# A change to a kernel

A Trainium2 kernel in Tile. Each change is traced through the code before it is run; then its result is given, and at the end why.

## The inputs

From the reference program:

~~~python
D_MODEL = 1024
BATCH = 1
SEQ = 1024
DEPTH = 1
CHUNK = 64
EPS = 1e-6
CONV_CH = D_MODEL
CONV_WIDTH = 31
SGU_CH = D_MODEL
SGU_GROUPS = 8
SGU_GROUP_CH = SGU_CH // SGU_GROUPS
SGU_BLOCK = 128
IN_WIDTH = 2 * CONV_CH + 2 * SGU_CH + 2 * D_MODEL
PEER_HEADS = 8
PEER_N_KEYS = 128
PEER_N_EXPERTS = PEER_N_KEYS * PEER_N_KEYS
PEER_TOPK = 16
PEER_D_KEY = 256
PEER_D_HALF = PEER_D_KEY // 2
PEER_TOKEN_BLOCK = 128
kernel_name = "hybrid_conv_sgu_peer_adaln_block"
_drawn_inputs = setup_inputs
def setup_inputs(seed: int = 0) -> dict:
    key = jax.random.key(seed)
    ks = jax.random.split(key, 24)
    f32 = jnp.float32
    L, D = DEPTH, D_MODEL
    def nrm(k, shape, scale):
        return jax.random.normal(k, shape, f32) * scale
    return {
        "x": nrm(ks[0], (BATCH, SEQ, D), 1.0),
        "c": nrm(ks[1], (BATCH, D), 1.0),
        "w_ada": nrm(ks[2], (L, D, 6 * D), 0.5 * D ** -0.5),
        "b_ada": nrm(ks[3], (L, 6 * D), 0.01),
        "g_norm1": 1.0 + nrm(ks[4], (L, D), 0.02),
        "w_in": nrm(ks[5], (L, D, IN_WIDTH), D ** -0.5),
        "conv_dw_w": nrm(ks[6], (L, CONV_WIDTH, CONV_CH), CONV_WIDTH ** -0.5),
        "conv_dw_b": nrm(ks[7], (L, CONV_CH), 0.01),
        "conv_ln_g": 1.0 + nrm(ks[8], (L, CONV_CH), 0.02),
        "conv_ln_b": nrm(ks[9], (L, CONV_CH), 0.01),
        "w_conv_out": nrm(ks[10], (L, CONV_CH, D), CONV_CH ** -0.5),
        "sgu_ln_g": 1.0 + nrm(ks[11], (L, SGU_CH), 0.02),
        "sgu_ln_b": nrm(ks[12], (L, SGU_CH), 0.01),
        "w_spatial": nrm(ks[13], (L, SGU_GROUPS, SGU_BLOCK, SGU_BLOCK), SGU_BLOCK ** -0.5),
        "b_spatial": 1.0 + nrm(ks[14], (L, SGU_GROUPS, SGU_BLOCK), 0.02),
        "w_sgu_out": nrm(ks[15], (L, SGU_CH, D), SGU_CH ** -0.5),
        "w_out": nrm(ks[16], (L, D, D), D ** -0.5),
        "g_norm2": 1.0 + nrm(ks[17], (L, D), 0.02),
        "w_query": nrm(ks[18], (L, D, PEER_HEADS * PEER_D_KEY), D ** -0.5),
        "sub_keys": nrm(ks[19], (L, PEER_HEADS, 2, PEER_N_KEYS, PEER_D_HALF), PEER_D_HALF ** -0.5),
        "expert_u": nrm(ks[20], (L, PEER_N_EXPERTS, D), D ** -0.5),
        "expert_v": nrm(ks[21], (L, PEER_N_EXPERTS, D), 1.0),
        "g_final": 1.0 + nrm(ks[22], (D,), 0.02),
    }
def setup_inputs(seed=0):
    import zlib
    import numpy as np
    out = dict(_drawn_inputs(seed))
    spreads = {}
    factors = {'g_norm1': 3.98,
     'conv_dw_b': 64.0,
     'conv_ln_g': 200.0,
     'conv_ln_b': 200.0,
     'sgu_ln_g': 99.017,
     'sgu_ln_b': 200.0,
     'b_spatial': 85.835,
     'g_final': 22.046,
     'g_norm2': 46.895}
    for name, (base, spread) in spreads.items():
        noise = np.random.default_rng([zlib.crc32(name.encode()), seed]).standard_normal(out[name].shape)
        drawn = base * np.exp(spread * noise) if base else spread * noise
        out[name] = jnp.asarray(drawn.astype(out[name].dtype))
    for name, factor in factors.items():
        out[name] = (out[name] * factor).astype(out[name].dtype)
    return out
~~~

## The kernel

This version passes the check below. Parts that the changes do not touch are left out, as marked.

~~~python
from contextlib import ExitStack
import concourse.bass as bass
import concourse.tile as tile
from concourse import mybir
from concourse.masks import make_identity
F32 = mybir.dt.float32
F32R = mybir.dt.float32r
BF16 = mybir.dt.bfloat16
I32 = mybir.dt.int32
U32 = mybir.dt.uint32
AF = mybir.ActivationFunctionType
OP = mybir.AluOpType
AX = mybir.AxisListType
P = 128
D = 1024
J = D // P
T = 1024
EPS = 1e-6
CW = 31
H = 8
K = 16
NEG = -3.0e38
NDT = 5
NA = T // P - NDT
# ... lines 25 to 42 stand in the diff
LEAD = 1.0
DLEAD = 0.3
DLAG = 1.0
def size(ap):
    n = 1
    for s in ap.shape[1:]:
        n *= s
    return n
class Plan:
    LAT = {"pe": 0.62, "dve": 0.15, "act": 0.16, "pool": 0.08, "dma": 0.9}
    def __init__(self, nc):
        self.nc = nc
        self.t = {"pe": 0.0, "dve": 0.0, "act": 0.0, "pool": 0.0, "dma": 0.0, "sp": 0.0}
        self.regs, self.rings = {}, {}
        self.bg, self.tasks, self.epoch = [], [], 0
        self.table = 0
        self.lead = LEAD
        self.late = False
    @property
    def now(self):
        return self.t["pe"]
    def _rec(self, ap):
        tl = ap.tensor
        r = self.regs.get(ap.name)
        if r is None:
            base = 0.0
            tag = getattr(tl, "tag", None)
            if tag is not None:
                ring = self.rings.setdefault(tag, [])
                ring.append(ap.name)
                nb = tl.tag_meta.bufs
                if len(ring) > nb:
                    o = self.regs[ring.pop(0)]
                    base = max([o[0]] + [t for d in o[1:] for t in d.values()])
            r = self.regs[ap.name] = (base, {}, {})
# ... lines 78 to 87 left out
    def ready(self, ap, eng=None, write=False):
        base, w, r = self._rec(ap)
        lo, hi = self._span(ap)
        t = base
        for d in ((w, r) if write else (w,)):
            for (a, b, e), x in d.items():
                if x > t and a < hi and lo < b and not (e == eng and (write or e == "pe")):
                    t = x
        return t
    def op(self, eng, cost, outs, ins):
        t = self.t[eng]
        who = "dma" if eng == "sp" else eng
        for ap in ins:
            t = max(t, self.ready(ap, eng))
        for ap in outs:
            t = max(t, self.ready(ap, who, True))
        self.t[eng] = end = t + cost
        if eng == "sp":
            self.t["dma"] = end = max(end + 0.65, self.t["dma"]) + self.xfer
            eng = "dma"
        x = end + self.LAT[eng]
        for ap in ins:
            r = self._rec(ap)[2]
            r[self._span(ap) + (eng,)] = x
        for ap in outs:
            _, w, r = self._rec(ap)
            lo, hi = self._span(ap)
            for d in (w, r):
                for k in [k for k in d if lo <= k[0] and k[1] <= hi]:
                    del d[k]
            w[(lo, hi, eng)] = x
        return x
    def mm(self, ps, w, x, start, stop):
# ... lines 121 to 131 stand in the diff
        return self.op("pe", 0.11, [ps], [x])
    def _v(self, outs, ins, n, f=1.0):
        return self.op("dve", (n * f + 139) / 960, outs, ins)
    def tt(self, out, a, b, op, f=1.0):
        self.nc.vector.tensor_tensor(out=out, in0=a, in1=b, op=op)
        return self._v([out], [a, b], size(out), f)
    def ts(self, out, a, s1, s2, op0, op1=None, f=0.5):
        if op1 is None:
            self.nc.vector.tensor_scalar(out, a, s1, s2, op0=op0)
        else:
            self.nc.vector.tensor_scalar(out, a, s1, s2, op0=op0, op1=op1)
        aps = [s for s in (s1, s2) if hasattr(s, "tensor")]
        return self.op("dve", (size(out) * f + 139) / 960 + 0.061 * len(aps), [out], [a] + aps)
    def stt(self, out, a, s, b, op0, op1, accum_out=None):
        kw = {} if accum_out is None else {"accum_out": accum_out}
        self.nc.vector.scalar_tensor_tensor(out, a, s, b, op0=op0, op1=op1, **kw)
        aps = [s] if hasattr(s, "tensor") else []
        return self.op("dve", (size(out) + 139) / 960 + 0.061 * len(aps), [out] + list(kw.values()), [a, b] + aps)
# ... lines 150 to 155 left out
    def reduce(self, out, x, axis=AX.X):
        self.nc.vector.tensor_reduce(out=out, in_=x, op=OP.add, axis=axis)
        return self._v([out], [x], size(x))
    def act(self, out, a, func, accum_out=None, **kw):
# ... lines 160 to 165 left out
        load = sets.get(func, self.table) != self.table
        self.table = sets.get(func, self.table)
        return self.op("act", (size(out) + 112) / 1200 + 0.093 * len(aps) + 1.3 * load,
                       [out] + ([] if accum_out is None else [accum_out]), [a] + aps)
    def acopy(self, out, a):
        self.nc.scalar.copy(out, a)
        return self.op("act", (size(out) + 112) / 1200, [out], [a])
    def ew(self, out, a, b, op):
        return self.tt(out, a, b, op)
    def sub(self, out, a, b):
        return self.tt(out, a, b, OP.subtract)
    def split(self, hi, lo, x):
        yield self.ready(x)
# ... lines 179 to 185 stand in the diff
            w[k] = self.t["dma"] + self.LAT["dma"]
    def store(self, out, src):
        if not self.late:
            return self.load(out, src)
        self.nc.gpsimd.dma_start(out, src)
        x = self.op("pool", 1.0, [], [src])
        self.t["dma"] = x = max(x + 0.65, self.t["dma"]) + size(src) * 4 * src.shape[0] / 360e3
# ... lines 193 to 199 stand in the diff
    def add(self, gen, urgent=False, free=False):
        g = [gen, 0.0, False, -1 if free else 0 if urgent else 1]
        self.bg.append(g)
        return g
    def task(self, gen):
        g = [gen, 0.0, True, self.epoch]
        self.tasks.append(g)
        self.step(g)
        return g
    def step(self, g):
        if not self.alive(g) or g[0].gi_running:
            return
        r = next(g[0], "end")
        if r == "end":
            (self.tasks if g[2] else self.bg).remove(g)
        else:
            g[1] = r or 0.0
    def tick(self):
        go = True
        while go:
            go = False
            now = max(self.now, self.t["dve"])
            for g in list(self.tasks):
                if g[1] <= now:
                    go = True
                    self.step(g)
            for g in sorted(self.bg, key=lambda g: g[3]):
                if g[1] <= self.now and (g[3] < 0 or self.t["dve"] <= self.now + self.lead):
                    self.step(g)
                    go = True
                    if self.alive(g):
                        self.bg.remove(g)
                        self.bg.append(g)
                    break
    def alive(self, g):
        return g in (self.tasks if g[2] else self.bg)
    def drain(self, gs, also=()):
        while any(self.alive(g) for g in gs):
            before = dict(self.t)
            for g in sorted((g for g in (*gs, *also) if self.alive(g)), key=lambda g: g[1]):
                self.step(g)
                for x in list(self.tasks):
                    if x[1] <= self.t["dve"] and self.alive(x):
                        self.step(x)
            if before == self.t:
                rest = [x for x in self.tasks if x not in gs and not x[0].gi_running]
                if rest:
                    self.step(min(rest, key=lambda g: g[1]))
    def flush(self, age=0):
        self.drain([g for g in self.tasks if g[3] <= self.epoch - age and g[3] >= 0])
def build(ctx, tc, I, O):
    nc = tc.nc
    out = O["out"]
    pl = Plan(nc)
    ctx.enter_context(tc.manual_schedule())
    dram = ctx.enter_context(tc.tile_pool(name="dram", bufs=1, space=bass.MemoryType.DRAM))
    rows_d = dram.tile([4, D], F32, name="rows_d")
    h1_d = dram.tile([T, D], F32, name="h1_d")
# ... lines 258 to 264 stand in the diff
    ident = cst.tile([P, P], F32, name="ident")
    make_identity(nc, ident)
    eps = cst.tile([P, 1], F32, name="eps")
    nc.vector.memset(eps, EPS)
# ... lines 269 to 276 stand in the diff
        vals = rp.tile([P, H, 2, K], F32, name="vals", tag="vals")
        idx = rp.tile([P, H, 2, K], U32, name="idx", tag="idx")
        def top16(*rows):
            for lo in (0, 8):
                o = slice(lo, lo + 8)
                for v, ix, x in rows:
                    nc.vector.max(out=v[:, o], in_=x)
                    pl._v([v[:, o]], [x], size(x))
                for v, ix, x in rows:
                    nc.vector.max_index(out=ix[:, o], in_max=v[:, o], in_values=x)
# ... lines 287 to 291 left out
        scs = []
        def fetch(q):
            while (t, q) not in stored:
                yield pl.now + 1.0
            sc = rp.tile([P, 4, P], F32, name="sc", tag="sc", bufs=2)
            pl.load(sc, sc_d[t * P:(t + 1) * P, q * 512:(q + 1) * 512].rearrange("t (a b) -> t a b", a=4))
            scs.append(sc)
        yield from fetch(0)
        yield from fetch(1)
        for q in range(4):
            sc = scs[q]
            yield pl.ready(sc)
            for a in (0, 2):
                h = (q * 4 + a) // 2
                top16(*[(vals[:, h, p, :], idx[:, h, p, :], sc[:, a + p, :]) for p in range(2)])
                yield
            if q < 2:
                yield from fetch(q + 2)
        idb = rp.tile([P, H, 2, K], BF16, name="idb", tag="idb")
        pl.vcopy(idb, idx)
        cand = rp.tile([P, H, 64], F32, name="cand", tag="sc", bufs=2)
        s1, s2 = vals[:, :, 0, :], vals[:, :, 1, :]
        for o, r0, nr, w in ((0, 0, 1, 16), (16, 1, 3, 8), (40, 4, 4, 4), (56, 8, 8, 1)):
            shp = [P, H, nr, w]
# ... lines 316 to 324 left out
        gate, i1f, i2f = dst
# ... lines 326 to 328 left out
        r2 = rp.tile([P, H, K], F32, name="r2", tag="r2")
        pl.ts(ta, pos, 3, None, OP.logical_shift_right)
        pl.ts(tb, pos, 2, None, OP.logical_shift_right)
        pl.stt(r1, tb, -5.0, ta, OP.add, OP.max)
        pl.stt(r1, pos, -47.0, r1, OP.add, OP.max)
        pl.ts(r1, r1, 1.0, -1.0, OP.max, OP.add)
        t2 = rp.tile([P, H, K], F32, name="t2", tag="ta")
        pl.ts(r2, r1, 8.0, 8.0, OP.mult, OP.add)
        pl.stt(r2, r1, 16.0, r2, OP.mult, OP.min)
        pl.ts(t2, r1, 4.0, 24.0, OP.mult, OP.add)
        pl.tt(r2, r2, t2, OP.min)
        pl.stt(r2, r1, 48.0, r2, OP.add, OP.min)
        pl.tt(r2, pos, r2, OP.subtract)
        yield
        for p, r, o in ((0, r1, i1f), (1, r2, i2f)):
            rb = rp.tile([P, H, K], BF16, name="rb", tag="tb")
            pl.vcopy(rb, r)
            shp = [P, H // 2, K, K]
            for q in range(2):
                hs = slice(q * H // 2, (q + 1) * H // 2)
                oh = rp.tile(shp, BF16, name="oh", tag="sc", bufs=2)
                pl.tt(oh, rb[:, hs, :].unsqueeze(2).to_broadcast(shp),
                      io16.unsqueeze(1).to_broadcast(shp), OP.is_equal, 0.5)
                pl.tt(oh, oh, idb[:, hs, p, :].unsqueeze(3).to_broadcast(shp), OP.mult)
                yield
                for n in (8, 4, 2):
                    pl.tt(oh[:, :, :n, :], oh[:, :, :n, :], oh[:, :, n:2 * n, :], OP.add, 0.5)
                pl.tt(o.rearrange("p (h k) -> p h k", h=H)[:, hs, :], oh[:, :, 0, :], oh[:, :, 1, :], OP.add)
                yield
        m = rp.tile([P, H], F32, name="m", tag="m")
        pl.vcopy(m, s[:, :, 0])
        f = pl.tt(s, s, m.unsqueeze(2).to_broadcast([P, H, K]), OP.subtract)
        yield f
        f = pl.act(s, s, AF.Exp)
        yield f
        z = rp.tile([P, H], F32, name="z", tag="zs")
# ... lines 365 to 460 stand in the diff
    ap = fctx.enter_context(tc.tile_pool(name="ap", bufs=1))
# ... lines 462 to 471 stand in the diff
        t_ = fc.tile(shape, F32, name=name)
        pl.load(t_, I[name])
        return t_
    def flat(w):
        return w.rearrange("p j c -> p (j c)")
    def weights():
        def w_v():
            for cb in range(2):
                for jq in range(4):
                    yield flat(I["w_v"][cb, jq])
        yield from w_v()
        for b in range(len(BLOCKS)):
# ... lines 484 to 497 left out
            if b + 1 < len(BLOCKS):
                yield from w_v()
# ... lines 500 to 507 left out
    def fetch_w():
        src = next(wsrc, None)
        if src is not None:
            raws.append(wp.tile([P, D], F32, name="raw", tag="raw", bufs=2))
            pl.load(raws[-1], src)
    def split_w():
        if raws:
            hi = wp.tile([P, D], F32R, name="whi", tag="whi", bufs=3)
            lo = wp.tile([P, D], F32R, name="wlo", tag="wlo", bufs=3)
            raw = raws.pop(0)
# ... lines 518 to 522 left out
    def next_w():
        hi, lo, g = ahead.pop(0)
        pl.drain([g])
# ... lines 526 to 532 left out
    def product(xh, xl, N):
# ... lines 534 to 537 left out
        for j in range(J):
            js = slice(j * P, (j + 1) * P)
# ... lines 540 to 542 left out
    def products_t(xh, xl, nt):
        for cb in range(2):
            pv = [psum() for _ in range(nt)]
            for jq in range(4):
# ... lines 547 to 549 left out
                for jj in range(2):
                    j = 2 * jq + jj
                    cs = slice(jj * 512, (jj + 1) * 512)
                    for t in range(nt):
                        sl = slice(t * P, (t + 1) * P)
                        mm3(pv[t], xh[:, j, sl], xl[:, j, sl], wh[:, cs], wl[:, cs], j == 0, j == J - 1)
# ... lines 556 to 558 left out
    ones = fc.tile([P, P], F32, name="ones")
    nc.vector.memset(ones, 1.0)
    pl.act(cT, cT, AF.Silu)
    mcol = fc.tile([P, 4, J], F32, name="mcol")
    def ada(ch):
        which, half = divmod(ch, 2)
        acc = tp.tile([P, 512], F32, name="acc", tag="acc", bufs=3)
        row = tp.tile([P, 512], F32, name="row", tag="acc", bufs=3)
        pl.load(row, I["b_ada"][ch:ch + 1, :].partition_broadcast(P))
        hs = slice(half * 512, (half + 1) * 512)
# ... lines 569 to 575 stand in the diff
        for j in range(J):
            w = raw[j // 2]
            yield pl.ready(w)
            if j == 0:
                pl.ts(acc, w[:, 0, :], cT[:, 0:1], None, OP.mult)
            else:
                pl.stt(acc, w[:, j % 2, :], cT[:, j:j + 1], acc, OP.mult, OP.add)
            if j % 2:
                fetch(j // 2 + 3)
        yield pl.ready(acc)
        ps = psum()
        pl.mm(ps, ones, acc, True, True)
        f = pl.tt(row, row, ps, OP.add)
        yield f
        if which in (3, 4):
            pt = psum()
            for a in range(4):
                pl.tr(pt[:, a * P:(a + 1) * P], row[:, a * P:(a + 1) * P], ident)
            src = pt.rearrange("p (a b) -> p a b", a=4)[:, :, 0]
            js = slice(half * 4, half * 4 + 4)
            if which == 3:
                pl.vcopy(mcol[:, 2, js], src)
            else:
                pl.stt(mcol[:, 3, js], src, 1.0, cols[:, 6, js], OP.add, OP.mult)
        if which == 4:
            pl.load(acc, I["g2"][half:half + 1, :].partition_broadcast(P))
            yield pl.ready(acc)
            yield pl.stt(acc, row, 1.0, acc, OP.add, OP.mult)
            pl.load(rows_d[2:3, hs], acc[0:1, :])
        else:
            r = {2: 0, 5: 1, 3: 3}[which]
            pl.load(rows_d[r:r + 1, hs], row[0:1, :])
    held = []
    def to_T(xn, hi, lo, sl, ca, cb, spill=None):
        while len(held) > 1:
            yield max(pl.now, pl.t["dve"]) + 0.1
# ... lines 612 to 614 left out
        for b in range(2):
# ... lines 616 to 619 left out
            for a in range(4):
                j = b * 4 + a
                src = pt[:, a * P:(a + 1) * P]
# ... lines 623 to 638 left out
        yield pl.act(sq, x, AF.Square, accum_out=ss)
        r = tp.tile([P, 1], F32, name="rstd", tag="rstd", bufs=4)
        yield pl.act(r, ss, AF.Sqrt, bias=eps, scale=1.0 / D)
        yield pl.recip(r)
        yield pl.act(o, x, AF.Copy, scale=r)
# ... lines 644 to 654 left out
    NM = max(n for _, n in BLOCKS) * P
# ... lines 656 to 659 left out
        return tp.tile([P, NM], F32, name=name, tag="ts", bufs=5)
# ... lines 661 to 675 left out
    def v_of(nh, nl, nt):
# ... lines 677 to 680 left out
        def norm(t):
            st = tp.tile([P, 2, 6], F32, name="bst", tag="bst")
# ... lines 683 to 747 left out
    class Conv:
        def __init__(self, b, nn):
            self.N, self.nn = BLOCKS[b][1] * P, nn
            self.zs, self.done, self.free, self.out = {}, [], [], []
            self.zc = big("zc")
            self.gen = pl.add(conv(self.zc, self.zs, self.done, self.N, self.free, self.out, b + 1), True)
        def glu(self, j):
            N = self.N
            pv = product(*self.nn, N)
            pg = product(*self.nn, N)
# ... lines 758 to 769 left out
    def front(b, nn, v, cv):
        t0, nt = BLOCKS[b]
        nxt = BLOCKS[b + 1] if b + 1 < len(BLOCKS) else None
        N = nt * P
# ... lines 774 to 809 left out
        for m in range(J):
            pg = product(nh, nl, N)
# ... lines 812 to 820 left out
        for m in range(J):
            pg = product(nh, nl, N)
            pl.act(sga[:, m, :N], pg[:, :N], AF.Sigmoid)
        pl.drain([cv.gen])
# ... lines 825 to 836 left out
        pl.drain(ada_todo[:1])
# ... lines 838 to 845 left out
        def gate1(cb):
            g1s.append(tp.tile([P, 512], F32, name="g1r", tag="acc", bufs=3))
            pl.load(g1s[cb], rows_d[0:1, cb * 512:(cb + 1) * 512].partition_broadcast(P))
        gate1(0)
        def residual(t, cb, po):
            hs = slice(cb * 512, (cb + 1) * 512)
# ... lines 852 to 857 left out
        def n2_T(t):
# ... lines 859 to 861 left out
            pl.drain(ada_todo[:2])
# ... lines 863 to 891 left out
        if nxt:
            pl.drain([ng])
        v = v_of(*nn, nxt[1]) if nxt else None
        pl.drain(n2g)
        rg = pl.add(rows(), True)
        if nxt:
            pl.drain([rg])
        pl.tick()
        cv = Conv(b + 1, nn) if nxt else None
        last = []
        def scores(q4, a, qT, sk):
# ... lines 903 to 905 left out
            def store():
                yield pl.ready(ps)
                so = tp.tile([P, NM // P, P], F32, name="so", tag="so", bufs=2)
                yield pl.acopy(so[:, :nt, :], ps[:, :N].rearrange("p (t k) -> p t k", t=nt))
                c = (4 * q4 + a) * P
                pl.store(sc_d[t0 * P:(t0 + nt) * P, c:c + P].rearrange("(t p) k -> p t k", p=P), so[:, :nt, :])
                if a == 3:
                    stored.update((t0 + t, q4) for t in range(nt))
# ... lines 914 to 926 left out
        pl.late = not nxt
        scores(*last.pop())
        pl.flush()
        pl.late = False
# ... lines 931 to 940 left out
    for tag in ("zc", "sga", "gh", "gl", "nh", "nl"):
        w = big(tag, F32R if tag[1] in "hl" else F32).rearrange("p j n -> p (j n)")
        for a in range(w.shape[1] // D):
            i = len(pieces)
            if i < 16:
                wa = w[:, a * D:(a + 1) * D].bitcast(F32)
                pl.load(wa, flat(I["w_ada"][i // 4, i % 4]))
                pieces.append(wa)
    for _ in range(2):
        fetch_w()
    for _ in range(2):
# ... lines 952 to 955 left out
    for ch in range(4):
        acc = tp.tile([P, 512], F32, name="acc", tag="acc", bufs=3)
        ps = psum()
        for j in range(J):
            w = pieces[4 * ch + j // 2][:, j % 2 * 512:(j % 2 + 1) * 512]
            if j % 2:
                if j == 1:
                    pl.ts(acc, w, cT[:, j:j + 1], None, OP.mult)
                else:
                    pl.stt(acc, w, cT[:, j:j + 1], acc, OP.mult, OP.add)
            else:
                pl.mm(ps[0:1, :], cT[:, j:j + 1], w, j == 0, False)
            pl.tick()
        pl.mm(ps[0:1, :], ones[:, 0:1], acc, False, True)
        row = tp.tile([P, 512], F32, name="row", tag="acc", bufs=3)
        pl.acopy(row[0:1, :], ps[0:1, :])
        for a in range(4):
            pl.mm(pm[:, ch * 4 + a:ch * 4 + a + 1], row[0:1, a * P:(a + 1) * P], ones[0:1, 0:1], True, True)
    pieces.clear()
    for i in range(2):
        pl.tt(mcol[:, i, :], pm[:, i * J:(i + 1) * J], cols[:, 7 + i, :], OP.add)
    pl.stt(mcol[:, 1, :], mcol[:, 1, :], 1.0, cols[:, 0, :], OP.add, OP.mult)
    pl.drain([ng])
    v = v_of(*nn, BLOCKS[0][1])
    def rest_of_ada(i, chs):
        while any(pl.alive(g) for g in ada_todo[:i]):
            yield pl.now + 1.0
        for ch in chs:
# ... lines 984 to 1010 stand in the diff
        nn, v, cv = front(b, nn, v, cv)
    fctx.close()
    pl.lead = DLEAD
    def final(pool, tmp, sq, y, t):
        g2 = tmp()
        pl.load(g2, rows_d[1:2, :].partition_broadcast(P))
        yield pl.ready(g2)
        pl.tt(y, y, g2, OP.mult)
        h = tmp()
        pl.load(h, h1_d[t * P:(t + 1) * P, :])
        yield from final2(pool, sq, y, h, None, t, tmp)
    def final2(pool, sq, y, h, gf, t, tmp=None):
        yield pl.ready(h)
        f = pl.tt(y, y, h, OP.add)
        if gf is None:
            gf = tmp()
            pl.load(gf, I["gf"][0:1, :].partition_broadcast(P))
        ss = pool.tile([P, 1], F32, name="fss", tag="fss", bufs=4)
        yield f
        yield pl.act(sq(), y, AF.Square, accum_out=ss)
        r = pool.tile([P, 1], F32, name="rstd", tag="rstd", bufs=4)
        yield pl.act(r, ss, AF.Sqrt, bias=eps, scale=1.0 / D)
        pl.recip(r)
        yield max(pl.ready(r), pl.ready(gf))
        pl.stt(y, y, r, gf, OP.mult, OP.mult)
        pl.load(out[t * P:(t + 1) * P, :], y)
    dctx = ExitStack()
    dq1 = dctx.enter_context(tc.tile_pool(name="dq1", bufs=1))
    dq = dctx.enter_context(tc.tile_pool(name="dq", bufs=1))
    dp = dctx.enter_context(tc.tile_pool(name="dp", bufs=1))
    pa = dctx.enter_context(tc.tile_pool(name="pa", bufs=1, space=bass.MemoryType.PSUM))
    pr = dctx.enter_context(tc.tile_pool(name="pr", bufs=8 - 1 - NK, space=bass.MemoryType.PSUM))
# ... lines 1043 to 1048 left out
    class Rows:
        def __init__(self):
            self.order = row_order()
            self.raw, self.two, self.queue = {}, {}, []
            self.fetch()
        def fetch(self):
            k = next(self.order, None)
            if k is not None:
                self.raw[k] = dq1.tile([P, D], F32, name="raw", tag="raw", bufs=NRAW)
                x, i = k
                pl.load(self.raw[k], flat(I["uT"][i]) if x == "u" else I["v"][i * P:(i + 1) * P, :])
        def split(self, x, i):
# ... lines 1061 to 1063 left out
            hi = (dq1 if x == "u" else dp).tile([P, D], F32R, name=x + "h", tag=x + "h", bufs=nb)
            lo = (dq if x == "u" else dp).tile([P, D], F32R, name=x + "l", tag=x + "l", bufs=nb)
            while (x, i) not in self.raw:
                pl.drain([self.two[self.queue[0][1]][2]])
            raw = self.raw.pop((x, i))
            e = [False, (x, i)]
            self.queue.append(e)
            def work():
                yield from pl.split(hi, lo, raw)
                e[0] = True
                while self.queue and self.queue[0][0]:
                    self.queue.pop(0)
                    self.fetch()
            self.two[x, i] = hi, lo, pl.task(work())
        def get(self, x, i):
# ... lines 1079 to 1090 stand in the diff
        keep = dctx.enter_context(tc.tile_pool(name="keep", bufs=1))
        ra = [(keep.tile([P, P], I32, name=f"e{a}"), keep.tile([P, P], F32, name=f"ga{a}"),
               keep.tile([P, P], F32, name=f"aa{a}")) for a in range(NA)]
        ga = dctx.enter_context(tc.tile_pool(name="ga", bufs=1))
        known = []
        order = []
        ended = set()
        def finish(y, a):
            yield from final(ga, tmp, sq, y, NDT + a)
            ended.add(a)
        dots = sums = 0
        def further():
            nonlocal dots, sums
            while len(known) < len(routed):
                i = len(known)
                pl.load(ra[i][0], e_d[i])
                pl.load(ra[i][1], ga_d[i])
                known.append(i)
            a, b = dots // P, sums // P
            ok = b < a and (b in (0, NA - 1) or b - 1 in ended)
            if a in known and (dots - P <= sums or not ok):
                order.append((a, 0, dots % P))
                dots += 1
            elif ok:
                order.append((b, 1, sums % P))
                sums += 1
# ... lines 1117 to 1120 left out
        def issue():
# ... lines 1122 to 1124 left out
            nc.gpsimd.indirect_dma_start(out=w, out_offset=None, in_=I["v" if ph else "u"],
                                         in_offset=bass.IndirectOffsetOnAxis(ap=ra[a][0][:, k:k + 1], axis=0))
# ... lines 1127 to 1135 left out
        for n in range(2 * NA * P):
# ... lines 1137 to 1145 left out
            e, gate, aa = ra[a]
            if ph == 0 and k == 0:
                n2 = ga.tile([P, D], F32, name="n2", tag="n2")
                pl.load(n2, n2_d[a * P:(a + 1) * P, :])
                ready = max(ready, pl.ready(n2))
            yield ready
            if ph == 0:
                pl.stt(sq(), w, 1.0, n2, OP.mult, OP.mult, accum_out=aa[:, k:k + 1])
            elif k == 0:
                ya = ga.tile([P, D], F32, name="ya", tag="n2" if a == NA - 1 else "ya")
                pl.ts(ya, w, aa[:, 0:1], None, OP.mult)
            else:
                pl.stt(ya, w, aa[:, k:k + 1], ya, OP.mult, OP.add)
            if k == P - 1:
                if ph == 0:
                    yield pl.ready(aa)
                    yield pl.act(aa, aa, AF.Gelu_apprx_tanh)
                    pl.tt(aa, aa, gate, OP.mult)
                else:
                    pl.add(finish(ya, a))
    gs, nfs = [], []
    for j in range(J):
        tag = ("hh", "hl")[j % 2]
        nfs.append(dq1.tile([P, NB], F32, name="nfr", tag=tag, bufs=4))
    rows_ = Rows()
    rows_.split("u", 0)
    n2h = dq.tile([P, J, NB], F32R, name="n2h", tag="n2h")
    n2l = dq.tile([P, J, NB], F32R, name="n2l", tag="n2l")
    for j in range(J):
        pl.load(nfs[j], n2t_d[:, j, :])
    rows_.fetch()
    pl.drain([rows_.two["u", 0][2]])
    for j in range(J):
        gs.append(pl.task(pl.split(n2h[:, j, :], n2l[:, j, :], nfs[j])))
    pl.drain(gs, list(pl.bg))
    g_all = [[None, None] for _ in range(2)]
    units = [(t, 0) for t in range(2 * NDT - NK)]
# ... lines 1183 to 1195 stand in the diff
    seq = [(rot if c == "r" else per).pop(0) for c in PATTERN]
    half = (len(seq) + 1) // 2
    halves = [seq[:half], seq[half:]]
    hs_ = {}
    gating, adds, evacs = [], [], []
    def u_piece(s, b, uh, ul, ge=None):
        n = 2 * s + b
        while len(evacs) > (1 if n < 2 * PRE else 0):
            evacs.pop(0)()
        if n < 2 * PRE and n % 2:
# ... lines 1206 to 1208 left out
        gts = g_all[s // GI]
        bs = slice(b * PIECE, (b + 1) * PIECE)
        for j in range(J):
            js = slice(j * P, (j + 1) * P)
            mm3(pp[:, :PIECE], uh[:, js], ul[:, js], n2h[:, j, bs], n2l[:, j, bs], j == 0, j == J - 1)
            pl.tick()
        hh, hl, ts_ = hs_[s]
        out_of = []
        while s >= PRE and len(gating) > 2:
            pl.step(gating[0])
        if ge is None:
            ge = dp.tile([P, PIECE], F32, name="ge", tag="ge", bufs=3)
        def gated():
            yield pl.ready(pp)
            f = pl.act(ge, pp[:, :PIECE], AF.Gelu_apprx_tanh)
            out_of.append(1)
# ... lines 1225 to 1232 stand in the diff
        gating.append(g)
        ts_.append(g)
        evacs.append(lambda: [pl.step(g) for _ in range(9) if not out_of])
    def u_row(s):
        hs_[s] = (dq1.tile([P, NB], F32R, name="hh", tag="hh", bufs=4),
                  dq1.tile([P, NB], F32R, name="hl", tag="hl", bufs=4), [])
        return rows_.get("u", s)
    def add_y(x, ps, first):
        yield pl.ready(ps)
        if first:
            pl.vcopy(yb[:, x, :], ps)
        else:
            pl.tt(yb[:, x, :], yb[:, x, :], ps, OP.add)
    def v_unit(pr_, x):
        t, dh = units[x]
        sl, ds_ = slice(t * P, (t + 1) * P), slice(dh * 512, (dh + 1) * 512)
        if x < NR:
            while len(adds) > 8 - 2 - NK:
                pl.drain([adds.pop(0)])
            ps = pr.tile([P, 512], F32, name="pr", tag="pr")
        else:
            ps = pkeep[x - NR]
        for ii in range(2):
            h_, l_, _ = hs_[2 * pr_ + ii]
            vh, vl = rows_.get("v", 2 * pr_ + ii)
            mm = lambda w, v_, a, z: pl.mm(ps, w[:, sl], v_[:, ds_], a, z)
            mm(h_, vh, ii == 0 and (x < NR or pr_ == 0), False)
            mm(h_, vl, False, False)
            mm(l_, vh, False, ii == 1 and (x < NR or pr_ == P // 2 - 1))
            pl.tick()
        if x < NR:
            adds.append(pl.task(add_y(x, ps, pr_ == 0)))
        if pr_ == P // 2 - 1:
            left[t] -= 1
            if left[t] == 0:
                ends.append(pl.task(end(t, [g for g in adds if pl.alive(g)])))
    left, ends, last = [2] * NDT, [], {}
    def final_loads():
        for k, src in (("g2", rows_d[1:2, :]), ("gf", I["gf"][0:1, :])):
            last[k] = dq1.tile([P, D], F32, name=k, tag="raw", bufs=NRAW)
            pl.load(last[k], src.partition_broadcast(P))
        last["y"] = dq.tile([P, NDT, D], F32, name="yf", tag="n2h")
        last["h"] = dq.tile([P, NDT, D], F32, name="hf", tag="n2l")
        for t in range(NDT):
            pl.load(last["h"][:, t, :], h1_d[t * P:(t + 1) * P, :])
    def end(t, gs):
        while any(pl.alive(g) for g in gs):
# ... lines 1280 to 1283 left out
        yield max(pl.ready(a) for a in srcs + [last["g2"]])
# ... lines 1285 to 1287 left out
        yield from final2(dp, lambda: dq1.tile([P, D], BF16, name="fsq", tag="hl", bufs=4), y,
                          last["h"][:, t, :], last["gf"], t)
    def first_rows():
        ges = [None, None]
        for _ in range(2):
# ... lines 1293 to 1305 left out
        pl.drain(hs_[0][2] + hs_[1][2])
        for hf in range(2):
            for x in halves[hf]:
                v_unit(0, x)
            if hf == 0:
                pl.drain(hs_[2][2])
                rows_.split("v", 2)
                rows_.split("u", 4)
        pl.drain(hs_[3][2])
        rows_.split("v", 3)
    first_rows()
    for s in range(PRE, P + 2):
# ... lines 1318 to 1320 left out
        if s % 2 == 0:
            for ii in range(2):
                pl.drain(hs_[2 * pr_ + ii][2])
# ... lines 1324 to 1336 left out
    pl.drain(adds)
    pl.drain(ends)
    while pl.bg:
        pl.drain(list(pl.bg))
# ... lines 1341 to 1387 left out
~~~

## The check

Each version is built for the chip and then run in the instruction-level simulator with its race detector on. The run must end, and the outputs must be finite and agree with the reference within bounds. A version can fail by a data race, a semaphore race, a deadlock, NaN or inf, wrong values, a read of memory that it has not written, or a refusal by the build. The simulator fills memory that was never written with NaN and refuses most reads of bytes that still belong to an earlier tile. Tile gives a tile its slot at its first write; tiles of one tag take their slots in the order in which the code first writes them, while other ready work may be reordered; a deadlock over slots is found when the kernel is built. The race detector takes semaphore waits and drains, with what follows from them, as order. Queue order serves between TensorE's matmuls and transposes, except in the row-tile case below; on another engine it does not order a compute instruction's write after an earlier compute instruction's read, whatever the distance. It also counts as data races, when nothing orders them, two engines on one PSUM bank and 32-partition quadrant, reads included; two matmuls from different row tiles of one tiling mode into one bank and quadrant; and two Pool instructions in which different Q7 cores both read or both write the same 16 partitions, the cores being counted from each operand's start partition. A wait on an engine's compute instruction covers its earlier compute instructions. Most reads of SBUF or PSUM bytes last written under another tensor's name are refused, padding included.

## Change 1, to the kernel above

~~~diff
--- before.py
+++ after.py
@@ -25,18 +25,12 @@
 NB = NDT * P
 PIECE = NB // 2
 BLOCKS = [(0,3),(3,2),(5,3)]
-TC = 32
-NCH = NB // TC
+ZW = 1280
 NST = 6
 NRAW = 2
-NSO = 2
-NPG = 3
-NTK = 4
 GI = 4
 PATTERN = "rpprp" * 2
 PRE = 4
-RG = 160
-RP = 1
 NK = 6
 NGB = 6
 NZ = 4
@@ -121,11 +115,11 @@
         n = size(x)
         self.nc.tensor.matmul(ps, w, x, start=start, stop=stop)
         if w.dtype == F32:
-            c = max(n / 600, 0.213)
+            c = n / 600 + 0.01
         elif w.dtype == BF16:
-            c = max(n, 64) / 2400 + 0.0025
+            c = max(n, 64) / 2400 + 0.064
         else:
-            c = max(n, 256) / 2400 + 0.0025
+            c = max(n, 256) / 2400 + 0.0135
         return self.op("pe", c, [ps], [w, x])
     def tr(self, ps, x, ident):
         self.nc.tensor.transpose(ps, x, ident)
@@ -179,7 +173,7 @@
         yield self.acopy(hi, x)
         yield self.sub(lo, x, hi.bitcast(F32))
     def gathered(self, out, idx):
-        t = self.op("pool", 1.04, [out], [idx])
+        t = self.op("pool", 1.43, [out], [idx])
         self.t["dma"] = max(t + 0.6, self.t["dma"]) + 1.456
         w = self._rec(out)[1]
         for k in w:
@@ -193,7 +187,7 @@
         self._rec(src)[2][self._span(src) + ("dma",)] = x + self.LAT["dma"]
         self._rec(out)[1][self._span(out) + ("dma",)] = x + self.LAT["dma"]
     def load(self, out, src):
-        self.nc.sync.dma_start(out, src)
+        self.last = self.nc.sync.dma_start(out, src)
         self.xfer = size(out) * 4 * out.shape[0] / 360e3
         ok = lambda x: hasattr(x.tensor, "tag_meta")
         return self.op("sp", 0.45, [out] if ok(out) else [], [src] if ok(src) else [])
@@ -258,7 +252,8 @@
     n2_d = dram.tile([T - NB, D], F32, name="n2_d")
     n2t_d = dram.tile([P, J, NB], F32, name="n2t_d")
     sc_d = dram.tile([T, 16 * P], F32, name="sc_d")
-    g_d = dram.tile([NCH, P, P * TC], F32, name="g_d")
+    g_d = dram.tile([P * P * NB, 1], F32, name="g_d")
+    g_v = g_d.rearrange("(p x) o -> p (x o)", p=P)
     e_d = dram.tile([NA, P, P], I32, name="e_d")
     ga_d = dram.tile([NA, P, P], F32, name="ga_d")
     cst = ctx.enter_context(tc.tile_pool(name="cst", bufs=1))
@@ -269,8 +264,8 @@
     io16 = cst.tile([P, K, K], BF16, name="io16")
     nc.gpsimd.iota(io16, pattern=[[1, K], [0, K]], base=0, channel_multiplier=0,
                    allow_small_or_imprecise_dtypes=True)
-    iorep = cst.tile([P, P, NTK], BF16, name="iorep")
-    nc.gpsimd.iota(iorep, pattern=[[1, P], [0, NTK]], base=0, channel_multiplier=0,
+    tok = cst.tile([P, NDT], F32, name="tok")
+    nc.gpsimd.iota(tok, pattern=[[P, NDT]], base=0, channel_multiplier=1,
                    allow_small_or_imprecise_dtypes=True)
     stored = set()
     def route(rp, t, dst):
@@ -365,96 +360,47 @@
         pl.reduce(z, s)
         pl.recip(z)
         pl.tt(gate.rearrange("p (h k) -> p h k", h=H), s, z.unsqueeze(2).to_broadcast([P, H, K]), OP.mult)
-    class Scatter:
-        NQ = P // NTK
-        def __init__(self, sb, psp):
-            self.sb, self.psp = sb, psp
-            self.routed, self.tiles, self.pgs, self.evacd = [], [], {}, 0
-            self.so, self.made = [], 0
-            self.gens = [pl.add(self.prepare(), free=True), pl.add(self.produce()),
-                         pl.add(self.multiply(), free=True), pl.add(self.evacuate(), free=True)]
-        def prepare(self):
-            for t in range(NDT):
-                while not self.routed or len(self.tiles) > 0:
-                    yield pl.now + 0.5
-                r = self.routed.pop(0)
-                yield max(pl.ready(x) for x in r)
-                gT = self.sb.tile([P, P], F32, name="gT", tag="gT")
-                iB = self.sb.tile([P, 2, P], BF16, name="iB", tag="iB")
-                gB = self.sb.tile([P, 3, P], BF16, name="gB", tag="gB")
-                pg = self.psp.tile([P, 512], F32, name="pg", tag="pg")
-                for a, x in enumerate(r):
-                    pl.tr(pg[:, a * P:(a + 1) * P], x, ident)
-                pl.acopy(gT, pg[:, 0:P])
-                pl.acopy(iB.rearrange("p a b -> p (a b)"), pg[:, P:3 * P])
-                yield pl.acopy(gB[:, 0, :], gT)
-                for i in (1, 2):
-                    yield pl.tt(gT, gT, gB[:, i - 1, :], OP.subtract)
-                    yield pl.acopy(gB[:, i, :], gT)
-                self.tiles.append((gB, iB))
-        def onehots(self, n):
-            gB, iB = self.tiles[0]
-            q = n % self.NQ
-            sl = slice(q * NTK, (q + 1) * NTK)
-            o1 = self.sb.tile([P, P, NTK], BF16, name="o1", tag="o1", bufs=2)
-            o2 = self.sb.tile([P, P, NTK], BF16, name="o2", tag="o2", bufs=3)
-            yield max([pl.ready(x, None, True) for x in (o1, o2)] + [pl.ready(iB), pl.ready(gB)])
-            for a, o in enumerate((o1, o2)):
-                pl.tt(o, iorep, iB[:, a, sl].unsqueeze(1).to_broadcast([P, P, NTK]), OP.is_equal, 0.5)
-            return o1, o2, gB[:, :, sl]
-        def scaled(self, o1, o2, g):
-            so = self.sb.tile([P, 3, P, NTK], BF16, name="so", tag="so", bufs=NSO)
-            yield max(pl.ready(o1), pl.ready(so, None, True))
-            shp = [P, 3, P, NTK]
-            pl.tt(so, o1.unsqueeze(1).to_broadcast(shp), g.unsqueeze(2).to_broadcast(shp), OP.mult, 0.5)
-            return o2, so
-        def produce(self):
-            n, last = 0, None
-            while n < NDT * self.NQ or last:
-                if last:
-                    while len(self.so) > 1:
-                        yield pl.now + 0.2
-                    r = yield from self.scaled(*last)
-                    self.so.append(r)
-                    last = None
-                    if n % self.NQ == 0:
-                        self.tiles.pop(0)
-                if self.tiles:
-                    last = yield from self.onehots(n)
-                    n += 1
-                    self.made = n
-                else:
-                    yield pl.now + 0.3
-        def multiply(self):
-            for n in range(NDT * self.NQ):
-                while not self.so or n - self.evacd > NPG - 1:
-                    yield pl.now + 0.1
-                o2, so = self.so.pop(0)
-                pg = self.psp.tile([P, 512], F32, name="pg", tag="pg").rearrange("p (t i) -> p t i", t=NTK)
-                yield max(pl.ready(so), pl.ready(pg, None, True))
-                for v in range(NTK):
-                    for a in range(3):
-                        pl.mm(pg[:, v, :], o2[:, :, v], so[:, a, :, v], a == 0, a == 2)
-                self.pgs[n] = pg
-        def evacuate(self):
-            nq = TC // NTK
-            for n in range(NDT * self.NQ):
-                ch, q = divmod(n, nq)
-                if q == 0:
-                    sts = [self.sb.tile([P, P // 4, TC], F32, name="st", tag="st", bufs=NST) for _ in range(4)]
-                while n not in self.pgs:
-                    yield pl.now + 0.2
-                pg = self.pgs.pop(n)
-                yield pl.ready(pg)
-                for a, st in enumerate(sts):
-                    dst = st[:, :, q * NTK:(q + 1) * NTK].rearrange("p i t -> p t i")
-                    if q == 0:
-                        yield pl.ready(dst, None, True)
-                    pl.acopy(dst, pg[:, :, a * 32:(a + 1) * 32])
-                    if q == nq - 1:
-                        yield pl.ready(dst)
-                        pl.store(g_d[ch][:, a * 32 * TC:(a + 1) * 32 * TC], st.rearrange("p i t -> p (i t)"))
-                self.evacd = n + 1
+    SYNC = mybir.DependencyInfo(mybir.DependencyClass.Sync, mybir.DependencyReason.DATA)
+    zeroed, heads = [], []
+    def zeros(zt):
+        for x in range(0, P * NB, ZW):
+            yield max(pl.now, pl.t["dma"])
+            pl.load(g_v[:, x:x + ZW], zt)
+            yield pl.now + 4.0
+        zeroed.append(1)
+    def scatter(t, gate, i1f, i2f):
+        yield max(pl.ready(i1f), pl.ready(i2f))
+        at = rp.tile([P, P], I32, name="at", tag="at", bufs=3)
+        pl.stt(i1f, i2f, float(P), i1f, OP.mult, OP.add)
+        pl.ts(at, i1f, float(NB), tok[:, t:t + 1], OP.mult, OP.add)
+        while not zeroed:
+            yield pl.now + 2.0
+        yield max(pl.ready(at), pl.ready(gate))
+        before = []
+        for h in range(H):
+            now = []
+            for k in range(h * K, (h + 1) * K):
+                nc.gpsimd.nop()
+                i = nc.gpsimd.indirect_dma_start(
+                    out=g_d, out_offset=bass.IndirectOffsetOnAxis(ap=at[:, k:k + 1], axis=0),
+                    in_=gate[:, k:k + 1], in_offset=None, compute_op=OP.add).ins
+                tc.declare_no_dep(i, group="sc", keep=before, reason="other tokens, or other experts")
+                for o in before:
+                    tc.add_manual_dep(i, o.name, SYNC, reason="sums of gates")
+                tc.add_to_no_dep_group("sc", i)
+                pl.op("pool", 1.43, [], [gate, at])
+                now.append(i)
+            before = now
+            yield max(pl.now, pl.t["pool"] - 30.0)
+        heads.append(before)
+    def fence():
+        x = rp.tile([P, 1], F32, name="fence", tag="fence")
+        i = nc.gpsimd.memset(x, 0.0).ins
+        for hs in heads:
+            for o in hs:
+                tc.add_manual_dep(i, o.name, SYNC, reason="sums of gates")
+        tc.declare_fence(i, group="sc")
+        return i
     rp = ctx.enter_context(tc.tile_pool(name="rp", bufs=1))
     fctx = ExitStack()
     ap1 = fctx.enter_context(tc.tile_pool(name="ap1", bufs=1))
@@ -462,10 +408,7 @@
     fc = fctx.enter_context(tc.tile_pool(name="fc", bufs=1))
     wp = fctx.enter_context(tc.tile_pool(name="wp", bufs=2))
     tp = fctx.enter_context(tc.tile_pool(name="tp", bufs=4))
-    sctx = ExitStack()
-    gsb = sctx.enter_context(tc.tile_pool(name="gsb", bufs=1, side="right"))
-    psp = fctx.enter_context(tc.tile_pool(name="psp", bufs=8 - NPG, space=bass.MemoryType.PSUM))
-    pgp = sctx.enter_context(tc.tile_pool(name="pgp", bufs=NPG, side="right", space=bass.MemoryType.PSUM))
+    psp = fctx.enter_context(tc.tile_pool(name="psp", bufs=8, space=bass.MemoryType.PSUM))
     def psum():
         return psp.tile([P, 512], F32, name="ps", tag="ps")
     def cload(name, shape):
@@ -569,7 +512,7 @@
         raw = []
         def fetch(jq):
             if jq < 4:
-                raw.append(gsb.tile([P, 2, 512], F32, name="aw", tag="st", bufs=NST))
+                raw.append(fc.tile([P, 2, 512], F32, name="aw", tag="aw", bufs=NST))
                 pl.load(raw[jq], I["w_ada"][ch, jq])
         for jq in range(3):
             fetch(jq)
@@ -984,27 +927,23 @@
             yield from ada(ch)
     for i, chs in enumerate(((4, 5), (6, 7, 8, 9), (10, 11))):
         ada_todo.append(pl.add(rest_of_ada(i, chs)))
-    sct = Scatter(gsb, pgp)
+    routed, scs = [], []
     def routes():
-        for t in range(NDT):
-            while len(sct.routed) > 1:
-                yield pl.now + 1.0
-            r = [rp.tile([P, P], F32, name=n, tag=n, bufs=2) for n in ("gate", "i1f", "i2f")]
-            yield from route(rp, t, r)
-            sct.routed.append(r)
-        for a in range(NA):
-            rg[3] = 2
-            while sct.made < (RG, NDT * sct.NQ)[min(a, 1)]:
-                yield max(pl.now, pl.t["dve"]) + 1.0
-            rg[3] = 1 if a else RP
-            r = [rp.tile([P, P], F32, name=n, tag=n, bufs=2) for n in ("gate", "i1f", "i2f")]
-            yield from route(rp, NDT + a, r)
+        for t in range(T // P):
+            gate = rp.tile([P, P], F32, name="gate", tag="gate", bufs=4)
+            i1f, i2f = [rp.tile([P, P], F32, name=n, tag=n, bufs=2) for n in ("i1f", "i2f")]
+            yield from route(rp, t, (gate, i1f, i2f))
+            if t < NDT:
+                scs.append(pl.add(scatter(t, gate, i1f, i2f)))
+                continue
             e = rp.tile([P, P], I32, name="e", tag="s")
-            pl.stt(e, r[1], float(P), r[2], OP.mult, OP.add)
-            pl.load(e_d[a], e)
-            pl.load(ga_d[a], r[0])
-            routed.append(a)
-    routed = []
+            pl.stt(e, i1f, float(P), i2f, OP.mult, OP.add)
+            pl.load(e_d[t - NDT], e)
+            pl.load(ga_d[t - NDT], gate)
+            routed.append(t - NDT)
+    zt = fc.tile([P, ZW], F32, name="zt")
+    nc.gpsimd.memset(zt, 0.0)
+    pl.add(zeros(zt), free=True)
     cv = None
     rg = pl.add(routes())
     for b, blk in enumerate(BLOCKS):
@@ -1079,12 +1018,14 @@
             hi, lo, g = self.two[x, i]
             pl.drain([g])
             return hi, lo
+    fences = []
     def load_g(q):
         gts = []
         for hf in range(2):
-            gt = dp.tile([P, NCH // 2, GI * TC], F32, name="gt", tag="gt", bufs=4)
-            pl.load(gt, g_d[hf * NCH // 2:(hf + 1) * NCH // 2, :, q * GI * TC:(q + 1) * GI * TC]
-                    .rearrange("c p x -> p c x"))
+            gt = dp.tile([P, GI, PIECE], F32, name="gt", tag="gt", bufs=4)
+            pl.load(gt, g_v[:, q * GI * NB:(q + 1) * GI * NB].rearrange("p (i t) -> p i t", i=GI)
+                    [:, :, hf * PIECE:(hf + 1) * PIECE])
+            tc.add_manual_dep(pl.last.ins, fences[0].name, SYNC, reason="sums of gates")
             gts.append(gt)
         return gts
     def gathers():
@@ -1183,13 +1124,13 @@
     units += [(t, dh) for t in range(NDT) for dh in range(2) if (t, dh) not in units]
     NR = len(units) - NK
     yb = dp.tile([P, NR, 512], F32, name="yb")
-    pkeep = []
+    pk = dctx.enter_context(tc.tile_pool(name="pk", bufs=1, space=bass.MemoryType.PSUM))
+    pkeep = [pk.tile([P, 512], F32, name=f"pk{i}") for i in range(NK)]
+    pl.step(pl.add(gathers(), True))
     def scattered():
-        pl.drain(sct.gens, [rg])
-        sctx.close()
-        pk = dctx.enter_context(tc.tile_pool(name="pk", bufs=1, space=bass.MemoryType.PSUM))
-        pkeep.extend(pk.tile([P, 512], F32, name=f"pk{i}") for i in range(NK))
-        pl.step(pl.add(gathers(), True))
+        while len(heads) < NDT:
+            pl.drain([g for g in (rg, *scs) if pl.alive(g)][:1], [g for g in pl.bg])
+        fences.append(fence())
         g_all[0][:] = load_g(0)
         g_all[1][:] = load_g(1)
     rot, per = list(range(NR)), list(range(NR, NR + NK))
@@ -1225,8 +1166,7 @@
             while gts[b] is None:
                 yield max(pl.now, pl.t["dve"]) + 0.3
             yield max(f, pl.ready(gts[b]))
-            gv = ge.rearrange("p (c t) -> p c t", t=TC)
-            pl.tt(gv, gv, gts[b][:, :, (s % GI) * TC:(s % GI + 1) * TC], OP.mult)
+            pl.tt(ge, ge, gts[b][:, s % GI, :], OP.mult)
             yield from pl.split(hh[:, bs], hl[:, bs], ge)
             gating.remove(g)
         g = pl.task(gated())
~~~

### Trace

1. The diff in order.
 - Constants: `ZW = 1280` arrives; the chunk and one-hot constants go.
 - `mm` and `gathered`: planner costs only. `load` keeps `self.last`.
 - `g_d` becomes `[P * P * NB, 1]`, with the view `g_v` of 128 rows. `iorep` goes and `tok` `[P, 5]` arrives.
 - `Scatter` goes. `zeros`, `scatter` and `fence` arrive, with tags `at` (3) and `fence` in `rp`.
 - Pools `gsb` and `pgp` go; `psp` takes 8 banks; the `aw` tiles move to `fc`.
 - `routes` covers all 8 tiles with tag `gate` at 4; `zt` is new in `fc`.
 - `load_g` reads `g_v` with a manual dependency on the fence. `pk` and `gathers` start earlier; `scattered` drains the routes and scatters.
 - The gate multiply reads `gts[b][:, s % GI, :]`.

2. Space. `gsb` held gT 512, iB 512, gB 768, o1 2048, o2 3072, so 6144 and st 24576 bytes, 37632 in all. The front now adds aw 24576, zt 5120, two more gate slots 1024 and at 1536, 32256 bytes, plus small fence and tok tiles, and loses iorep (1024). The front shrinks. In the last phase `gt` is 4*320*4 = 5120 bytes a slot, against 10*128*4 = 5120 before. `rp` grows by about 2.5 KiB, and iorep gives back 1 KiB. The old right-hand pool was closed before `gathers` opened its pools, so that phase grows by only about 1.5 KiB. The total cannot be formed from the printed lines.

3. PSUM. The front holds 8 banks in `psp`, released by `fctx.close()`. Later `pa` (its tiles are left out; the `8 - 1 - NK` reserves one bank), `pr` with 8-1-6 = 1 and `pk` with 6 make 8. `pk` opens before `v_unit` uses `pkeep`. No bank is counted twice.

4. Does the address match the reader? `stt` gives i2*128 + i1, at most 16383. `ts` gives that times 640 plus `tok`, at most 16383*640 + 639 = 10485759, the last element of 16384*640. This is below 2^24, so VectorE's fp32 arithmetic, which the Trainium skill's VectorE page calls exact below that, gives exact int32. Row p of `g_v` has 128*640 = 81920 elements, so p is i2 and the column is i1*640 + token. `load_g(q)` takes columns q*2560 onward as 4 by 640 and cuts 320 tokens: i1 = 4q + i, which `s % GI` selects. The old matmul put i2 on partitions (`o2` as weights) and i1 along the row. The layouts agree.

5. `tok` has pattern `[[P, NDT]]` and multiplier 1: element (p, t) is 128t + p. Token index and offset agree, and `tok[:, t:t + 1]` is an fp32 pointer scalar. `ge` and the slice are both `[P, 320]`.

6. Is every byte of `g_d` written before it is accumulated on or read? `zeros` steps x = 0, 1280, ..., 80640: 64 stores of 1280 columns cover 81920. `zt` is memset before them. A scatter is traced only when `zeroed` is non-empty, so all 64 stores precede it in program order, under the same tile. They are not in group "sc", so Tile's write-after-write tracking still orders each scatter behind them. No NaN remains under an accumulate.

7. Two accumulating DMAs in flight on one element lose an addition, per the Trainium skill's DMA page. Within a head, a DMA for k has 128 partitions with distinct tokens, so its indices are distinct. Two k of one head on the same token are different members of that head's top 16, hence different experts. So the 16 undeclared DMAs write disjoint elements.

8. Across heads the same token can choose the same expert. For h = 0, `before` is empty. For h = 1 each DMA gets a Sync edge from all 16 of h = 0, also kept by `keep=before`. For h = 7 the edges come from h = 6, each of which waited for h = 5 before issue, so earlier heads follow transitively. Between tiles t and t+1 the tokens differ, so starting with an empty `before` is sound.

9. Is the reader behind all sums? `heads` gets the last head's 16 DMAs per tile; `scattered` loops until there are 5 entries. The fence is a Pool memset with Sync edges from all 80. Each `load_g` DMA gets an edge from the fence, later calls too, and `fences[0]` exists before the first. `pl.last` is the load just made. Order runs scatter, fence, load through completion waits, which closes this place. How `declare_fence` treats the automatic edges is not printed.

10. Slots. Could route t+2 overwrite `i1f` while scatter t still reads it? Tile tracks accessors, so the danger is a cycle. `scatter` consumes `i1f` and `i2f` right after its first yield, while a route has many yields before it writes them; background generators go round in turn. The reads of tile t are traced well before the first write of t+2.

11. `at` with 3 slots: at(3) needs every DMA of one of tiles 0 to 2 finished. If scatter 3's first DMA were traced on Pool ahead of the last heads of tiles 0, 1 and 2, a cycle would arise. Tiles 0 to 2 are routed after block 0 and tiles 3 and 4 only after block 1's scores are stored, and each head yields to `pl.t["pool"] - 30.0`. Tile 0 has 8 heads at about 23 µs of Pool time, interleaved with tiles 1 and 2. It starts first, and tile 3 must finish its whole route later. No printed line guarantees the margin, but the order favours it. `gate` with 4 has the same shape, with one more slot.

12. `gathers` now starts before routing ends. `further` handles an empty `routed`: `a in known` fails and `ok` is false at 0 < 0, so nothing is issued. The wait lines are left out. Gathers on Pool depend on `ra` tiles, loaded only after tile 5's route, which never waits for a gather in the printed code.

13. Drains. `scattered` drains the first live one of `rg` and `scs` while stepping all of `bg`; `step` skips dead or running generators. `zeros` pauses 4 µs per store, about 256 µs of planned time, within the front phase, so `zt` should not outlive `fc`.

14. Legality: the accumulating DMA is on gpsimd, where the Trainium skill's DMA page puts accumulates; source and destination are fp32 and the index is int32. `zt` and the fence tile are SBUF memsets on Pool.

15. Weighing: addresses, zeroing, head order and the fence all close. The riskiest access is the group of undeclared accumulates into `g_d`, closed by `tc.add_manual_dep(i, o.name, SYNC, reason="sums of gates")` together with distinct experts inside a head. The leftover risks are the `at` slot cycle and the detector's view of indirect writes. The forecast is that it passes.

Verdict before the run: it passes the check (chance of passing: 70 in 100).

### Result

The version deadlocked.

~~~text
DeadlockException: Deadlock detected!
Tile sc_14088 (needed by I-14089, InstDMACopy from kernel.py::190) is waiting for a slot of tag 'sc' (without tag= or offset=, a tile's tag is its name) of pool 'rp' (bufs=2); all of that tag's slots are held by sc_14064, sc_14066.
Tile gate_13861 (needed by I-14058, InstTensorTensor from kernel.py::130) is waiting for a slot of tag 'gate' (without tag= or offset=, a tile's tag is its name) of pool 'rp' (bufs=4); all of that tag's slots are held by gate_11683, gate_13061, gate_642, gate_7832.
If the tiles on a line above must be live at the same time, raise bufs= for their tag or give some of them another tag.
  line 1324, in kernel: with tile.TileContext(nc) as tc, ExitStack() as ctx:
~~~

## Trying a fix

I-14058, the last write of tile 4's route, needs a fifth `gate` slot. The four holders are tiles 0 to 3: gate_642, gate_7832, gate_11683 and gate_13061. SP waits behind it, since sc_14064 and sc_14066 are read by the next route's VectorE work. A `gate` is free only after its tile's 128 scatters, which need every zero store, paced by `pl.t["dma"]`. Stores left for the drain likely stand on SP behind sc_14088. The change's `bufs=4` sets it off. `scattered` also drains `rg` beside a snapshot of `bg`, so a scatter born there writes `at` and reads `i1f` too late. A repair can let routing finish without any scatter: five scatter slots for `gate` and `at`, indices formed in `routes`, and zero stores ended before `fctx.close()`.

~~~diff
--- before.py
+++ after.py
@@ -369,9 +369,5 @@
             yield pl.now + 4.0
         zeroed.append(1)
-    def scatter(t, gate, i1f, i2f):
-        yield max(pl.ready(i1f), pl.ready(i2f))
-        at = rp.tile([P, P], I32, name="at", tag="at", bufs=3)
-        pl.stt(i1f, i2f, float(P), i1f, OP.mult, OP.add)
-        pl.ts(at, i1f, float(NB), tok[:, t:t + 1], OP.mult, OP.add)
+    def scatter(gate, at):
         while not zeroed:
             yield pl.now + 2.0
@@ -931,9 +927,13 @@
     def routes():
         for t in range(T // P):
-            gate = rp.tile([P, P], F32, name="gate", tag="gate", bufs=4)
-            i1f, i2f = [rp.tile([P, P], F32, name=n, tag=n, bufs=2) for n in ("i1f", "i2f")]
+            gate = rp.tile([P, P], F32, name="gate", tag="gate" if t < NDT else "gd", bufs=NDT if t < NDT else 1)
+            i1f, i2f = [rp.tile([P, P], F32, name=n, tag=n, bufs=1) for n in ("i1f", "i2f")]
             yield from route(rp, t, (gate, i1f, i2f))
             if t < NDT:
-                scs.append(pl.add(scatter(t, gate, i1f, i2f)))
+                yield max(pl.ready(i1f), pl.ready(i2f))
+                at = rp.tile([P, P], I32, name="at", tag="at", bufs=NDT)
+                pl.stt(i1f, i2f, float(P), i1f, OP.mult, OP.add)
+                pl.ts(at, i1f, float(NB), tok[:, t:t + 1], OP.mult, OP.add)
+                scs.append(pl.add(scatter(gate, at)))
                 continue
             e = rp.tile([P, P], I32, name="e", tag="s")
@@ -944,9 +944,10 @@
     zt = fc.tile([P, ZW], F32, name="zt")
     nc.gpsimd.memset(zt, 0.0)
-    pl.add(zeros(zt), free=True)
+    zg = pl.add(zeros(zt), free=True)
     cv = None
     rg = pl.add(routes())
     for b, blk in enumerate(BLOCKS):
         nn, v, cv = front(b, nn, v, cv)
+    pl.drain([zg])
     fctx.close()
     pl.lead = DLEAD
~~~

Five `gate` and five `at` slots serve five scattered tiles, and the later gates have their own slot, freed by a store traced before the next route. `i1f` and `i2f` are then read only by VectorE work inside `routes`, so one slot each suffices. Space grows by 1024 bytes net: two gate slots and two `at` slots more, two index slots fewer. Remaining risks are that space, a cycle with the earlier gathers, and the detector's view of the scatters. Chance of passing: 66 in 100.

The patched version was refused by the build.

~~~text
ValueError: Not enough space for pool "ga" with 38.25 kb per partition, max_allocated=0 in MemoryType.SB. There was 38.1875 kb per partition left
  Pool allocated at kernel.py:1036
  line 1325, in kernel: with tile.TileContext(nc) as tc, ExitStack() as ctx:
~~~

### A second try, on top of the first

The run shows no slot deadlock, but the build stopped at space, so whether the first cause was right stays open; that patch fell short on bytes. Pool `ga` asks 38.25 KiB a partition and 38.1875 are left: 64 bytes short. The first patch added 1024 net to `rp`, which stays open beside `ga`: two `gate` slots, two `at` slots, minus one each of `i1f` and `i2f`, a `gd` slot being among the former. A repair must give back 64 bytes without taking a slot from the five scattered tiles. The `gd` slot of 512 can go: `r2` is as large, its last reader is the copy into `rb`, and the gate is first written after that. The pools over it stay as they are.

~~~diff
--- before.py
+++ after.py
@@ -927,5 +927,5 @@
     def routes():
         for t in range(T // P):
-            gate = rp.tile([P, P], F32, name="gate", tag="gate" if t < NDT else "gd", bufs=NDT if t < NDT else 1)
+            gate = rp.tile([P, P], F32, name="gate", tag="gate" if t < NDT else "r2", bufs=NDT if t < NDT else 1)
             i1f, i2f = [rp.tile([P, P], F32, name=n, tag=n, bufs=1) for n in ("i1f", "i2f")]
             yield from route(rp, t, (gate, i1f, i2f))
~~~

Sharing `r2` frees 512 bytes against 64 missing, so `ga` fits with 448 to spare. The gate of tiles 5 to 7 takes the slot after `r2` is read, and the next route's `r2` waits only for the store into `ga_d`, traced before it, so no cycle arises there. Left are a deadlock that the space error hid, likely around the early gathers, and the detector's view of the accumulating scatters. Chance of passing: 66 in 100.

The patched version passed the check.

The run confirms that the build orders and checks clean; it was not run on a chip. The patch cures the fault. It gives up the second `i1f` and `i2f` slots and 512 net bytes. A wait in `routes` for finished heads was another place. "`bufs=4` sets it off" is too narrow: the change raised that count from 2, and what it took away were the waits. The unfinished zero stores, and that nothing left out uses `r2` later, were guesses. No run tested `pl.drain([zg])` alone.

## Why change 1 failed

Under a manual schedule, a ring tile's next write waits for the last reader of the tile it replaces. It deadlocks if that reader is traced later, behind work that itself waits for the write, and no other slot of the tag can come free. This follows from each engine keeping the order of the trace.

Before the change `routes` held back with `while len(sct.routed) > 1` and, for the gathered tiles, with the loop on `sct.made`. The change removed both and put nothing between routing and the heads of `scatter`. Late heads alone do not close a cycle: something ahead of them must also wait behind I-14058. The message shows such a wait on SP, at the load of sc_14088, but not what held the scatters. Whether the late heads came from unfinished zero stores or from the sharing of Pool time, the runs do not separate. Five slots serve either case, since no scattered tile then needs another's slot.

The second refusal has its own rule: a slot added to a pool that stays open is paid for in every phase. `rp` is open beside `ga`, so its growth had to fit the fullest phase and not only the front.

On a chip. The build stops while the instructions are being ordered, so no program exists and nothing reaches a chip.

The trace in hindsight. Step 11 reached the right place and closed it wrongly. It saw that "No printed line guarantees the margin, but the order favours it", then passed `gate` by as "the same shape, with one more slot". It assumed that starting first means finishing before tile 4's route.

The planner's numbers spoke against leaning on that. A head is 16 × 1.43 = 22.9 µs of planned Pool time, a scatter 183 µs, and every live scatter shares one `pl.t["pool"]`. `tick` moves each stepped generator to the back of `bg`, so heads of different tiles can alternate and tile 0 can end late. Step 13 found about 256 µs of planned time for `zeros` but never carried it over as a delay before the first head. It also inferred from that figure that `zt` should not outlive `fc`, which nothing printed ensures: each store first waits for `pl.t["dma"]`, so 256 µs is a floor, and no line of the change ends `zeros` before `fctx.close()`. Searching `routes` for a line that holds back a new `gate` until the oldest tile's scatters are traced would have found none.

Step 10 trusted generators to go round in turn, but the drain in `scattered` steps a list of `bg` taken when it starts, so a scatter added during it is not stepped there. Step 11's other worry, `at` with 3 slots, is not in the message; the patched version gives it five. Step 15's pass rested on this margin. Step 2 said that the total could not be formed from the printed lines, and the first try's 1024 bytes overran it by 64.

To carry over. When a change lets separately stepped generators read a ring tile late under a manual schedule, look for a line that holds the next write back until the oldest tile's last reader is traced, for a slot for each tile that can be waiting, or for proof that nothing ahead of the late reader waits on that write. A favourable planned order is none of these.
